# A change to a kernel

A Trainium2 kernel in raw Bass. Each change is traced through the code before it is run; then its result is given, and at the end why.

## The inputs

From the reference program:

~~~python
D_MODEL = 1024
BATCH = 1
SEQ = 1024
DEPTH = 1
ATT_HEADS = 8
ATT_HEAD_DIM = 64
ATT_WIDTH = ATT_HEADS * ATT_HEAD_DIM
Q_BLOCK = 128
CONV_WIDTH = 512
CONV_TAPS = 31
SC_WIDTH = 512
SC_TAPS = 3
N_BRANCH = 3
_IN_SIZES = (ATT_WIDTH, ATT_WIDTH, ATT_WIDTH, ATT_HEADS,
             CONV_WIDTH, CONV_WIDTH, SC_WIDTH, SC_WIDTH, SC_WIDTH)
IN_COLS = sum(_IN_SIZES)
IN_SPLITS = [sum(_IN_SIZES[:i + 1]) for i in range(len(_IN_SIZES) - 1)]
N_EXPERTS = 32
N_GROUPS = 8
EXPERTS_PER_GROUP = N_EXPERTS // N_GROUPS
TOP_K = 2
EXPERT_FF = 512
DISPATCH_BLOCK = 256
DEEPNORM_ALPHA = (2 * DEPTH) ** 0.25
DEEPNORM_BETA = (8 * DEPTH) ** -0.25
LN_EPS = 1e-5
kernel_name = "fox_conformer_shortconv_grouped_moe_deepnorm"
_drawn_inputs = setup_inputs
def setup_inputs(seed: int = 0) -> dict:
    key = jax.random.key(seed)
    ks = jax.random.split(key, 24)
    f32 = jnp.float32
    L, D = DEPTH, D_MODEL
    nrm = lambda k, shape: jax.random.normal(k, shape, f32)
    x = nrm(ks[0], (BATCH, SEQ, D))
    w_in = nrm(ks[1], (L, D, IN_COLS)) * D ** -0.5
    b_forget = 3.0 + 0.1 * nrm(ks[2], (L, ATT_HEADS))
    conv_w = nrm(ks[3], (L, CONV_TAPS, CONV_WIDTH)) * CONV_TAPS ** -0.5
    conv_b = 0.02 * nrm(ks[4], (L, CONV_WIDTH))
    conv_ln_g = 1.0 + 0.02 * nrm(ks[5], (L, CONV_WIDTH))
    conv_ln_b = 0.02 * nrm(ks[6], (L, CONV_WIDTH))
    sc_w = nrm(ks[7], (L, SC_TAPS, SC_WIDTH)) * SC_TAPS ** -0.5
    w_branch = nrm(ks[8], (L, N_BRANCH, ATT_WIDTH, D)) * (ATT_WIDTH ** -0.5 * DEEPNORM_BETA)
    w_gate = nrm(ks[9], (L, N_BRANCH, D, D)) * D ** -0.5
    b_gate = 0.02 * nrm(ks[10], (L, N_BRANCH, D))
    w_out = nrm(ks[11], (L, D, D)) * (D ** -0.5 * DEEPNORM_BETA)
    ln1_g = 1.0 + 0.02 * nrm(ks[12], (L, D))
    ln1_b = 0.02 * nrm(ks[13], (L, D))
    w_up = nrm(ks[14], (L, N_EXPERTS, D, 2 * EXPERT_FF)) * D ** -0.5
    w_down = nrm(ks[15], (L, N_EXPERTS, EXPERT_FF, D)) * (EXPERT_FF ** -0.5 * DEEPNORM_BETA)
    ln2_g = 1.0 + 0.02 * nrm(ks[16], (L, D))
    ln2_b = 0.02 * nrm(ks[17], (L, D))
    w_router = nrm(ks[18], (D, N_EXPERTS)) * D ** -0.5
    b_router = 0.01 * nrm(ks[19], (N_EXPERTS,))
    return {"x": x, "w_in": w_in, "b_forget": b_forget, "conv_w": conv_w,
            "conv_b": conv_b, "conv_ln_g": conv_ln_g, "conv_ln_b": conv_ln_b,
            "sc_w": sc_w, "w_branch": w_branch, "w_gate": w_gate, "b_gate": b_gate,
            "w_out": w_out, "ln1_g": ln1_g, "ln1_b": ln1_b, "w_up": w_up,
            "w_down": w_down, "ln2_g": ln2_g, "ln2_b": ln2_b,
            "w_router": w_router, "b_router": b_router}
def setup_inputs(seed=0):
    import zlib
    import numpy as np
    out = dict(_drawn_inputs(seed))
    spreads = {}
    factors = {'b_forget': 34.808,
     'conv_b': 3.859,
     'conv_ln_g': 4.329,
     'conv_ln_b': 7.729,
     'b_gate': 5.446,
     'ln2_g': 8.203,
     'ln2_b': 8.23}
    for name, (base, spread) in spreads.items():
        noise = np.random.default_rng([zlib.crc32(name.encode()), seed]).standard_normal(out[name].shape)
        drawn = base * np.exp(spread * noise) if base else spread * noise
        out[name] = __import__('jax').numpy.asarray(drawn.astype(out[name].dtype))
    for name, factor in factors.items():
        out[name] = (out[name] * factor).astype(out[name].dtype)
    return out
~~~

## The kernel

This version passes the check below. Parts that the changes do not touch are left out, as marked.

~~~python
import numpy as np
import concourse.bass as bass
from concourse import mybir
from contextlib import ExitStack
FP32 = mybir.dt.float32
FP32R = mybir.dt.float32r
BF16 = mybir.dt.bfloat16
I32 = mybir.dt.int32
ALU = mybir.AluOpType
ACT = mybir.ActivationFunctionType
AX = mybir.AxisListType
P = 128
SEQ = 1024
D = 1024
KT = D // P
TT = SEQ // P
HALF = 512
HEADS, DH = 8, 64
W = 512
CT = W // P
CTAPS, STAPS = 31, 3
NBR = 3
# ... lines 23 to 25 left out
KC = 4
RING = 4
RING5 = 3
ROW_CONVW = 0
ROW_SCW = CTAPS
ROW_CONVB = ROW_SCW + STAPS
ROW_LNG = ROW_CONVB + 1
ROW_LNB = ROW_LNG + 1
ROW_BGATE = ROW_LNB + 1
ROWS = ROW_BGATE + NBR * D // W
NE, NG, EPG, TOPK = 32, 8, 4, 2
FF = 512
NBLK = NE + (SEQ * TOPK) // P
NB1 = NBLK + 1
NO_TOK, NO_ROW = 4 * SEQ, 8 * SEQ
UPT, DNT = D // P, FF // P
XT = UPT + DNT
RRAW, RSPL = 12, 6
ALPHA = 2.0 ** 0.25
EPS = 1e-5
MASKED = -1e30
KB = 1024
PASSES = 3
CONV_LINKS = CTAPS + STAPS
LN_D = 5
KINDS = ("g", "a", "c", "h", "b", "q", "k", "v")
COL = dict(g=G0, a=A0, c=C0, h=H0, b=B0, q=Q0, k=K0, v=V0)
NCH = 2 * len(KINDS)
RAW2 = 16 * CT * NCH // RING
def program(nc, x, w_in, b_forget, conv_w, conv_b, conv_ln_g, conv_ln_b, sc_w,
# ... lines 56 to 59 left out
    def at(name, shape, dtype, kb):
        return nc.alloc_sbuf_tensor_at(name, shape, dtype, offset=base + int(kb * KB))
    def sem(name):
        return ctx.enter_context(nc.semaphore(name))
    with ctx:
        ctx.enter_context(nc.sbuf_tensor("whole_map", [P, 207 * KB // 4], FP32))
# ... lines 66 to 95 left out
        stat = at("stat", [P, 2, 16], FP32, 206.125)
        eps = at("eps", [P, 1], FP32, 206.0625)
# ... lines 98 to 100 left out
        AUG = DH + 2
# ... lines 102 to 122 left out
        x1 = at("x1", [P, D], FP32, 128)
# ... lines 124 to 135 left out
        biota = at("biota", [P, NB1], FP32, 68.75)
        ones_e = at("ones_e", [P, NE], FP32, 69)
        tokm = at("tokm", [P, TT], FP32, 69.125)
        rowm = at("rowm", [P, TOPK, TT], FP32, 69.25)
        iota_p = at("iota_p", [P, P], FP32, 69.5)
        prb = at("prb", [P, TT, NE], FP32, 112)
        p2 = at("p2", [P, TT, NE], FP32, 113)
# ... lines 143 to 154 left out
        gates = at("gates", [P, TOPK, TT], FP32, 125.5)
# ... lines 156 to 159 left out
        bmap = at("bmap", [P, NBLK, NE], FP32, 127)
        by_rank = at("by_rank", [P, TOPK, TT, P], FP32, 48)
        by_blk = at("by_blk", [P, TOPK, TT, NB1], FP32, 56)
        vals = at("vals", [P, TOPK, TT, 3, NB1], FP32, 133)
        expert_i = at("expert_i", [P, NBLK], I32, 203)
        last_i = at("last_i", [P, 1], I32, 203.1875)
        tail_i = at("tail_i", [P, 1], I32, 203.9375)
        tok_tab = at("tok_tab", [P, NB1], I32, 203.21875)
        row_tab = at("row_tab", [P, NB1], I32, 203.4375)
        gate_tab = at("gate_tab", [P, NB1], FP32, 203.65625)
        tok_i = at("tok_i", [P, 1], I32, 203.875)
        row_i = at("row_i", [P, 1], I32, 203.90625)
# ... lines 172 to 178 left out
        ye = at("ye", [P, D], FP32, 76)
        e_first = at("e_first", [P, UPT, D], FP32, 80)
        sil = at("sil", [P, FF], FP32, 112)
        hid = at("hid", [P, FF], FP32, 114)
        e_raw = at("e_raw", [P, RRAW, D], FP32, 144)
        comb = at("comb", [P, TT, D], FP32, 80)
        zout = at("zout", [P, 2, D], FP32, 116)
        lng2 = at("lng2", [P, D], FP32, 124)
        lnb2 = at("lnb2", [P, D], FP32, 128)
        ps = ctx.enter_context(nc.psum_tensor("ps", [P, 8, HALF], FP32))
        forget_d = nc.dram_tensor("forget_d", [HEADS, 2, 2, SEQ], FP32, kind="Internal").ap()
        conv_d = nc.dram_tensor("conv_d", [W, SEQ], FP32, kind="Internal").ap()
        sc_d = nc.dram_tensor("sc_d", [W, SEQ], FP32, kind="Internal").ap()
        x1_d = nc.dram_tensor("x1_d", [SEQ, D], FP32, kind="Internal").ap()
        y_d = nc.dram_tensor("y_d", [TOPK * SEQ, D], FP32, kind="Internal").ap()
        rows_in, wf_in, forget_out = sem("rows_in"), sem("wf_in"), sem("forget_out")
        consts, pads, xt_t, xt_h, xt_l = sem("consts"), sem("pads"), sem("xt_t"), sem("xt_h"), sem("xt_l")
        cols_t, cols_ok, wf_h, wf_l, f_mm, f_act, f_dve = (sem(n) for n in (
# ... lines 197 to 215 left out
        ms_h, ms_l, y_mm, y1_ok, ln6, x1_ok, x1_out = (sem(n) for n in (
            "ms_h", "ms_l", "y_mm", "y1_ok", "ln6", "x1_ok", "x1_out"))
        rt_t1, rt_c, rt_m, rt_lc, rt_mm, lg_ok = (sem(n) for n in ("rt_t1", "rt_c", "rt_m", "rt_lc", "rt_mm", "lg_ok"))
        r_const, r_chain, r_exp, r_sel, r_cnt, r_vals, r_tab, r_done = (sem(n) for n in (
            "r_const", "r_chain", "r_exp", "r_sel", "r_cnt", "r_vals", "r_tab", "r_done"))
        eraw_in = [sem(f"eraw_in{i}") for i in range(RRAW)]
        e_h, e_used = sem("e_h"), sem("e_used")
        e_all = sem("e_all")
        e_l = sem("e_l")
        first_in = [sem(f"first_in{s}") for s in range(UPT)]
        xg_zero, tok_ok, row_ok, xg_in = sem("xg_zero"), sem("tok_ok"), sem("row_ok"), sem("xg_in")
        tx_ok, xe_h, xe_l, sil_ok, hid_ok = sem("tx_ok"), sem("xe_h"), sem("xe_l"), sem("sil_ok"), sem("hid_ok")
        th_ok, ht_h, ht_l, ye_ok, ye_out = sem("th_ok"), sem("ht_h"), sem("ht_l"), sem("ye_ok"), sem("ye_out")
        par9_in, comb_in, comb_s = sem("par9_in"), sem("comb_in"), sem("comb_s")
        add1 = [sem(f"add1_{t}") for t in range(4)]
        add2 = [sem(f"add2_{t}") for t in range(TT)]
        ln9, out_ok, out_dma = sem("ln9"), sem("out_ok"), [sem("out_dma0"), sem("out_dma1")]
        std3, std6, std9 = sem("std3"), sem("std6"), sem("std9")
        passed_sp, passed_pool, passed_dve, passed_pe = (sem(n) for n in ("passed_sp", "passed_pool", "passed_dve", "passed_pe"))
        block = ctx.enter_context(nc.Block())
        def flat(b, n=2):
            return ps[:, b:b + n, :].rearrange("p a b -> p (a b)")
        def tiles(b, n=2):
            return ps[:, b:b + n, :].rearrange("p a (k n) -> p (a k) n", n=P)
        def bank3(t):
            return (4, 5, 0, 1, 2, 3, 6, 7)[t]
        def nkeys(r):
            return 2 * (r // 2) + 2
        @block.sync
        def _(sp):
# ... lines 246 to 306 left out
            sp.dma_start(lng1[:], ln1_g[0].partition_broadcast(P)).then_inc(par6_in, 16)
            sp.dma_start(lnb1[:], ln1_b[0].partition_broadcast(P)).then_inc(par6_in, 16)
            def load(n, s0, src):
                sp.wait_ge(e_l, n + 1)
                sp.dma_start(e_raw[:, s0, :], src).then_inc(eraw_in[s0], 16)
            sp.dma_start(x_res[:], x[0, 0:P, :]).then_inc(xres_in, 16)
            for s in range(XT):
                load(s, s, w_up[0, 1, s * P:(s + 1) * P, :] if s < UPT else w_down[0, 0, (s - UPT) * P:(s - UPT + 1) * P, :])
            sp.wait_ge(x1_ok, 1)
            sp.dma_start(x1_d[0:P, :], x1[:]).then_inc(x1_out, 16)
            with nc.sync.Fori(1, TT) as t:
                sp.wait_ge(y1_ok, t + 1)
                sp.dma_start(x_res[:], x[0, bass.ds(t * P, P), :]).then_inc(xres_in, 16)
                sp.wait_ge(x1_ok, t + 1)
                sp.dma_start(x1_d[bass.ds(t * P, P), :], x1[:]).then_inc(x1_out, 16)
            sp.wait_ge(ms_l, 2 * TT)
            for s in range(UPT):
# ... lines 324 to 326 left out
            def load_step(b, n0):
                up_e = nc.sync.value_load(expert_i[0:1, bass.ds(b, 1)], min_val=0, max_val=NE - 1)
                dn_e = nc.sync.value_load(expert_i[0:1, bass.ds(b - 1, 1)], min_val=0, max_val=NE - 1)
                for s in range(XT):
                    if s < UPT:
                        src = w_up[0, bass.ds(up_e, 1), s * P:(s + 1) * P, :]
                    else:
                        src = w_down[0, bass.ds(dn_e, 1), (s - UPT) * P:(s - UPT + 1) * P, :]
                    load(n0 + s, s, src.rearrange("a p n -> (a p) n"))
            load_step(2, XT)
            sp.dma_start(lng2[:], ln2_g[0].partition_broadcast(P)).then_inc(par9_in, 16)
            sp.dma_start(lnb2[:], ln2_b[0].partition_broadcast(P)).then_inc(par9_in, 16)
            sp.wait_ge(x1_out, 16 * TT)
            sp.dma_start(comb[:], x1_d.rearrange("(t p) n -> p t n", p=P)).then_inc(comb_in, 16)
            with nc.sync.Fori(3, last_b + 1) as b:
                load_step(b, (b - 1) * XT)
            last_e = nc.sync.value_load(expert_i[0:1, bass.ds(last_b, 1)], min_val=0, max_val=NE - 1)
            for s in range(DNT):
                src = w_down[0, bass.ds(last_e, 1), s * P:(s + 1) * P, :]
                load(last_b * XT + s, s, src.rearrange("a p n -> (a p) n"))
            for t in range(TT):
                sp.wait_ge(out_ok, t + 1)
                sp.dma_start(out[0, t * P:(t + 1) * P, :], zout[:, t % 2, :]).then_inc(out_dma[t % 2], 16)
            for u in range(2):
                sp.wait_ge(out_dma[u], 16 * TT // 2)
        @block.gpsimd
        def _(pool):
            pool.sem_inc(qk_l, 1)
            nc.gpsimd.memset(ident[:], 0.0).then_inc(consts, 1)
            nc.gpsimd.memset(mask_b[:, 0:P], 0.0).then_inc(consts, 1)
            nc.gpsimd.memset(mask_b[:, P:2 * P], MASKED).then_inc(consts, 1)
            pool.wait_ge(consts, 3)
            nc.gpsimd.affine_select(out=ident[:], in_=ident[:], compare_op=ALU.not_equal, fill=1.0,
# ... lines 360 to 370 left out
            with nc.gpsimd.Fori(0, HEADS // 2) as i:
                for u in range(2):
                    pool.wait_ge(qk_h, 2 * i + u + 1)
                    nc.gpsimd.tensor_tensor(qk_lo[:, u], qk_raw[:], qk_hi[:, u], ALU.subtract).then_inc(qk_l, 1)
            pool.wait_ge(merge_ok, NBR * KT + 1)
            pool.wait_ge(wo_l, KT)
            def steps(dst, pattern, base, channel_multiplier):
                nc.gpsimd.iota(dst, pattern, base=base, channel_multiplier=channel_multiplier,
                               allow_small_or_imprecise_dtypes=True).then_inc(r_const, 1)
            steps(kneg[:], [[0, TT], [0, NG], [-1, EPG]], EPG, 0)
            steps(gneg[:], [[0, TT], [-1, NG]], NG, 0)
            steps(thr[:], [[0, NE], [P, TT - 1]], P, 0)
            steps(biota[:], [[1, NB1]], 0, 0)
            steps(iota_p[:], [[1, P]], 0, 0)
            steps(tokm[:], [[P, TT]], -NO_TOK, 1)
            steps(rowm[:], [[SEQ, TOPK], [P, TT]], -NO_ROW, 1)
            nc.gpsimd.memset(one_b[:], 1.0).then_inc(r_const, 1)
            nc.gpsimd.memset(ones_e[:], 1.0).then_inc(r_const, 1)
            pool.wait_ge(r_const, 9)
            nc.gpsimd.affine_select(out=tri_b[:], in_=one_b[:], compare_op=ALU.is_ge, fill=0.0,
                                    base=-1, pattern=[[1, P]], channel_multiplier=-1).then_inc(r_const, 1)
            def gather(b):
                if not isinstance(b, int) or b > 0:
                    pool.wait_ge(xg_in, 16 * b)
                    pool.sem_inc(passed_pool, 1)
                nc.gpsimd.tensor_copy(tok_i[:], tok_tab[:, bass.ds(b, 1)]).then_inc(tok_ok, 1)
                pool.wait_ge(tok_ok, b + 1)
                pool.wait_ge(tx_ok, b + 1)
                pool.sem_inc(passed_pool, 1)
                nc.gpsimd.indirect_dma_start(out=xg[:], out_offset=None, in_=x1_d,
                                             in_offset=bass.IndirectOffsetOnAxis(ap=tok_i[:], axis=0),
                                             bounds_check=SEQ - 1, oob_is_err=False).then_inc(xg_in, 16)
            def scatter(b1):
                if not isinstance(b1, int):
                    pool.wait_ge(ye_out, 16 * (b1 - 1))
                    pool.sem_inc(passed_pool, 1)
                nc.gpsimd.tensor_copy(row_i[:], row_tab[:, bass.ds(b1 - 1, 1)]).then_inc(row_ok, 1)
                pool.wait_ge(row_ok, b1)
                pool.wait_ge(ye_ok, b1 + 1)
                pool.sem_inc(passed_pool, 1)
                nc.gpsimd.indirect_dma_start(out=y_d, out_offset=bass.IndirectOffsetOnAxis(ap=row_i[:], axis=0),
                                             in_=ye[:], in_offset=None,
                                             bounds_check=TOPK * SEQ - 1, oob_is_err=False).then_inc(ye_out, 16)
            pool.wait_ge(r_vals, 1)
            pool.wait_ge(y_mm, TT)
            pool.wait_ge(r_tab, 1)
            nc.gpsimd.memset(xg[:], 0.0).then_inc(xg_zero, 1)
            pool.wait_ge(x1_out, 16 * TT)
            pool.wait_ge(xg_zero, 1)
            pool.wait_ge(r_done, 1)
            tail = nc.gpsimd.value_load(tail_i[0:1, 0:1], min_val=NE - 3, max_val=NBLK - 3)
            for b in range(3):
                gather(b)
            pool.wait_ge(comb_in, 16)
            nc.gpsimd.tensor_scalar(comb[:], comb[:], ALPHA, None, ALU.mult).then_inc(comb_s, 1)
            gather(3)
            scatter(1)
            gather(4)
            with nc.gpsimd.Fori(5, tail + 4) as b:
                scatter(b - 3)
                gather(b)
            for k in range(3):
                scatter(tail + 1 + k)
            pool.wait_ge(ye_out, 16 * (tail + 3))
            pool.wait_ge(comb_s, 1)
            pool.sem_inc(passed_pool, 1)
            def add(k, t, done):
                row = k * SEQ + t * P
                pool.dma_start(comb[:, t, :], y_d[row:row + P, :], accum_op=ALU.add).then_inc(done, 16)
            for t in range(TT + 1):
                if t < TT:
                    add(0, t, add1[t % 4])
                if t >= 1:
                    pool.wait_ge(add1[(t - 1) % 4], 16 * ((t - 1) // 4 + 1))
                    add(1, t - 1, add2[t - 1])
        @block.tensor
        def _(pe):
            def product(o, terms, nk, cut, start, stop):
                for k in nk:
                    for n, (st, mv) in enumerate(terms):
                        for h, c0, c1 in cut:
                            last = nc.tensor.matmul(o(h, c1 - c0), st(k), mv(k, c0, c1),
                                                    start=start and k == nk[0] and n == 0,
                                                    stop=h in stop and k == nk[-1] and n == PASSES - 1)
                return last
            HALVES = ((0, 0, HALF), (1, HALF, 2 * HALF))
# ... lines 457 to 518 left out
            def transpose_p(i, t):
                n = i * 2 * TT + t
                pe.wait_ge(norm_ok, n + 1)
                pe.wait_ge(pt_l, n + 1)
                for k in range(nkeys(t % TT)):
                    last = nc.tensor.transpose(tiles(4)[:, k, :], prob[:, t % 2, k * P:(k + 1) * P], ident[:])
                last.then_inc(t_ok, 1)
# ... lines 526 to 590 left out
            def route_x(t):
                pe.wait_ge(x1_ok, t + 1)
                pe.wait_ge(rt_c, t + 1)
                for k in range(KT):
                    last = nc.tensor.transpose(tiles(4)[:, k, :], x1[:, k * P:(k + 1) * P], ident[:])
                last.then_inc(rt_t1, 1)
            def route_mm(t):
                pe.wait_ge(rt_c, t + 2)
                for k in range(KT):
                    last = nc.tensor.matmul(ps[0:NE, 7, 0:P], w_rt[:, k, :], x1t[:, k, :], start=k == 0, stop=k == KT - 1)
                last.then_inc(rt_m, 1)
            def route_t(t):
                pe.wait_ge(rt_lc, t + 1)
                pe.wait_ge(lg_ok, t + 1)
                pe.sem_inc(passed_pe, 1)
                nc.tensor.transpose(ps[:, 6, 0:NE], lg_t[:], ident[0:NE, 0:NE]).then_inc(rt_mm, 1)
            SPLIT = 6
# ... lines 608 to 621 left out
            route_mm(TT - 1)
            route_t(TT - 1)
            pe.wait_ge(r_sel, 1)
            pe.wait_ge(r_const, 10)
            selv = sel_b[:].rearrange("p t e -> p (t e)")
            nc.tensor.matmul(ps[:, 0, 0:TT * NE], tri_b[:], selv, start=True, stop=True)
            nc.tensor.matmul(ps[:, 1, 0:TT * NE], one_b[:], selv, start=True, stop=True).then_inc(r_cnt, 1)
            pe.wait_ge(r_vals, 1)
            for k in range(TOPK):
                for t in range(TT):
                    last = nc.tensor.matmul(ps[:, 7, 0:3 * NB1], by_rank[:, k, t, :], vals[:, k, t].rearrange("p c b -> p (c b)"),
                                            start=k == 0 and t == 0, stop=k == TOPK - 1 and t == TT - 1)
            last.then_inc(r_tab, 1)
            def weights(n, s0, stat, s, banks, nk):
                pe.wait_ge(e_all, n + 1)
                sh, sl = stat
                for m, (st, w) in enumerate(((sh, e_hi), (sh, e_lo), (sl, e_hi))):
                    for h in range(2):
                        last = nc.tensor.matmul(ps[:, banks + h, :], st[:, s, :], w[:, s0 % RSPL, h * HALF:(h + 1) * HALF],
                                                start=s == 0 and m == 0, stop=s == nk - 1 and m == PASSES - 1)
                last.then_inc(e_used, 1)
            def transpose_x(b):
                pe.wait_ge(xg_in, 16 * (b + 1))
                for k in range(KT):
                    last = nc.tensor.transpose(tiles(4)[:, k, :], xg[:, k * P:(k + 1) * P], ident[:])
                last.then_inc(tx_ok, 1)
            def transpose_h(b):
                pe.wait_ge(hid_ok, b + 1)
                for k in range(DNT):
                    last = nc.tensor.transpose(ps[:, 6, k * P:(k + 1) * P], hid[:, k * P:(k + 1) * P], ident[:])
                last.then_inc(th_ok, 1)
# ... lines 653 to 680 left out
        def _(act):
# ... lines 682 to 730 left out
            def split_qk(head, u):
                act.wait_ge(qk_in, 48 * (head + 1))
                nc.scalar.activation(qk_hi[:, u], qk_raw[:], ACT.Copy).then_inc(qk_h, 1)
            def exponential(i, g):
                n, cut = i * 2 * TT + g, nkeys(g % TT) * P
                act.wait_ge(max_ok, n + 1)
                nc.scalar.activation(prob[:, g % 2, 0:cut], flat(2 * (g % 2))[:, 0:cut], ACT.Exp,
                                     bias=rmax[:, g % 2:g % 2 + 1], accum_out=rsum[:, g % 2:g % 2 + 1]).then_inc(exp_ok, 1)
            def split_pt(i, t):
                r = t % TT
                act.wait_ge(t_ok, i * 2 * TT + t + 1)
                nc.scalar.activation(pt_hi[:, t // 2 % 2, 0:nkeys(r), (r % 2) * P:(r % 2 + 1) * P], tiles(4)[:, 0:nkeys(r), :],
                                     ACT.Copy).then_inc(pt_h, 1)
            def output(i, t):
                u, r = t // TT, t % TT - 1
                act.wait_ge(o_ok, i * TT + (t + 1) // 2)
                nc.scalar.activation(qkv[u * DH:(u + 1) * DH, bass.ds(i, 1), r * P:(r + 2) * P].rearrange("p a n -> p (a n)"),
                                     ps[u * DH:(u + 1) * DH, 6, 0:2 * P], ACT.Copy).then_inc(o_out, 1)
            def split_v(i, half):
                act.wait_ge(v_t, 2 * i + half + 1)
                nc.scalar.activation(v_hi[:, half * KC:(half + 1) * KC, :], tiles(7, 1), ACT.Copy).then_inc(v_h, 1)
# ... lines 752 to 776 left out
                def chunk(i, c):
                    act.wait_ge(raw_in[c], RAW2 + 16 * (m * KT + i + 1))
                    act.wait_ge(used5, (m * KT + i) * RING5 + c + 1)
                    nc.scalar.activation(w_hi[:, c], w_raw[:, c], ACT.Copy).then_inc(hi5, 1)
                def gate(i):
                    act.wait_ge(used5, (m * KT + i) * RING5 + 2 + RING5)
                    act.wait_ge(merge_ok, m * KT + i + 1)
                    bias = cols[:].rearrange("p r j -> p (r j)")[:, bass.ds(i + (ROW_BGATE + 2 * m) * CT, 1)]
                    nc.scalar.activation(gate_s[:], flat(0), ACT.Sigmoid, bias=bias).then_inc(gate_ok, 1)
# ... lines 786 to 801 left out
            def split_ms(t):
                nc.scalar.activation(ms_hi[:], merged[:, :, bass.ds(t * P, P)], ACT.Copy).then_inc(ms_h, 1)
            def norm6(t):
                act.wait_ge(ln6, LN_D * t + 3)
                nc.scalar.activation(stat[:, 0, 14:15], stat[:, 0, 13:14], ACT.Sqrt, bias=eps[:]).then_inc(std6, 1)
            def copy_x1t(t):
                act.wait_ge(rt_t1, t + 1)
                nc.scalar.activation(x1t[:], tiles(4), ACT.Copy).then_inc(rt_c, 1)
            def split_wo(k):
                act.wait_ge(wo_in[k % 4], 16 * (k // 4 + 1))
                nc.scalar.activation(wo_hi[:, k, :], wo_raw[:, k % 4, :], ACT.Copy).then_inc(wo_h, 1)
# ... lines 813 to 819 left out
            def copy_logits(t):
                act.wait_ge(rt_m, t + 1)
                nc.scalar.activation(lg_t[:], ps[0:NE, 7, 0:P], ACT.Copy).then_inc(rt_lc, 1)
# ... lines 823 to 838 left out
            def split_first(s):
                act.wait_ge(first_in[s], 32)
                act.wait_ge(e_used, s + 1)
                nc.scalar.activation(e_hi[:, s % RSPL, :], e_first[:, s, :], ACT.Copy).then_inc(e_h, 1)
            def split(b, s):
                act.wait_ge(eraw_in[s], 16 * b)
                act.wait_ge(e_used, UPT + (b - 1) * XT + s + 1)
                nc.scalar.activation(e_hi[:, (UPT + s) % RSPL, :], e_raw[:, s, :], ACT.Copy).then_inc(e_h, 1)
            def split_x(b):
                act.wait_ge(tx_ok, b + 2)
                nc.scalar.activation(xe_hi[:], tiles(4), ACT.Copy).then_inc(xe_h, 1)
            def silu(b, n_up):
                act.wait_ge(e_used, n_up + RSPL)
                nc.scalar.activation(sil[:], ps[:, 1, :], ACT.Silu).then_inc(sil_ok, 1)
            def split_h(b):
                act.wait_ge(th_ok, b + 1)
                nc.scalar.activation(ht_hi[:], tiles(6, 1), ACT.Copy).then_inc(ht_h, 1)
            def result(b1, extra=0):
                act.wait_ge(e_used, UPT + b1 * XT + RSPL - extra)
                if not isinstance(b1, int):
                    act.wait_ge(ye_out, 16 * (b1 - 1))
                nc.scalar.activation(ye[:], flat(2), ACT.Copy, scale=gate_tab[:, bass.ds(b1 - 1, 1)]).then_inc(ye_ok, 1)
# ... lines 861 to 885 left out
            split_h(tail + 2)
            result(tail + 3, UPT)
            for t in range(TT):
                st = stat[:, t % 2, :]
                act.wait_ge(ln9, LN_D * t + 3)
                nc.scalar.activation(st[:, 14:15], st[:, 13:14], ACT.Sqrt, bias=eps[:]).then_inc(std9, 1)
        @block.vector
        def _(dve):
            def col(row, j):
                return cols[:].rearrange("p r j -> p (r j)")[:, bass.ds(j + row * CT, 1)]
            class Chain:
                def __init__(self, s, start=0):
                    self.s, self.start, self.n = s, start, 0
                def __call__(self, ins):
                    ins.then_inc(self.s, 1)
                    self.wait()
                def wait(self):
                    self.n += 1
                    dve.wait_ge(self.s, self.start + self.n)
# ... lines 905 to 910 left out
            dve.sem_inc(merge_ok, 1)
            dve.sem_inc(y1_ok, 1)
            dve.sem_inc(lg_ok, 1)
            dve.sem_inc(e_l, RRAW)
            for t in range(TT):
                dve.wait_ge(xt_h, t + 1)
                cut = xt_hi[:, :, t * P:(t + 1) * P]
# ... lines 918 to 980 left out
            def maximum(i, g):
                dve.wait_ge(s_ok, i * 2 * TT + g + 1)
                nc.vector.tensor_reduce(rmax[:, g % 2:g % 2 + 1], flat(2 * (g % 2))[:, 0:nkeys(g % TT) * P], AX.X, ALU.max,
                                        negate=True).then_inc(max_ok, 1)
            def normalize(i, g):
                n = i * 2 * TT + g
                dve.wait_ge(exp_ok, n + 1)
                nc.vector.reciprocal(rinv[:, g % 2:g % 2 + 1], rsum[:, g % 2:g % 2 + 1]).then_inc(inv_ok, 1)
                dve.wait_ge(inv_ok, n + 1)
                cut = prob[:, g % 2, 0:nkeys(g % TT) * P]
                nc.vector.tensor_scalar(cut, cut, rinv[:, g % 2:g % 2 + 1], None, ALU.mult).then_inc(norm_ok, 1)
            def split_pt(i, t):
                r = t % TT
                dve.wait_ge(pt_h, i * 2 * TT + t + 1)
                cut = (slice(None), t // 2 % 2, slice(0, nkeys(r)), slice((r % 2) * P, (r % 2 + 1) * P))
                nc.vector.tensor_tensor(pt_lo[cut], tiles(4)[:, 0:nkeys(r), :], pt_hi[cut], ALU.subtract).then_inc(pt_l, 1)
            def split_v(i, half):
                dve.wait_ge(v_h, 2 * i + half + 1)
                cut = (slice(None), slice(half * KC, (half + 1) * KC))
                nc.vector.tensor_tensor(v_lo[cut], tiles(7, 1), v_hi[cut], ALU.subtract).then_inc(v_l, 1)
# ... lines 1001 to 1015 left out
            def split_wo(k):
                dve.wait_ge(wo_h, k + 1)
                nc.vector.tensor_tensor(wo_lo[:, k, :], wo_raw[:, k % 4, :], wo_hi[:, k, :], ALU.subtract).then_inc(wo_l, 1)
            def split5(m, i, c):
                dve.wait_ge(hi5, (m * KT + i) * RING5 + c + 1)
                nc.vector.tensor_tensor(w_lo[:, c], w_raw[:, c], w_hi[:, c], ALU.subtract).then_inc(lo5, 1)
# ... lines 1022 to 1049 left out
            def split_ms(t):
                dve.wait_ge(ms_h, t + 1)
                for k in (0, KC):
                    nc.vector.tensor_tensor(ms_lo[:, k:k + KC], merged[:, k:k + KC, bass.ds(t * P, P)], ms_hi[:, k:k + KC],
                                            ALU.subtract).then_inc(ms_l, 1)
            def centre(src, st, gain, link, std, count):
                link(nc.vector.bn_stats(st[:, 0:6], src[:, 0:HALF]))
                nc.vector.bn_stats(st[:, 6:12], src[:, HALF:D]).then_inc(link.s, 1)
                link.wait()
                dve.sem_inc(passed_dve, 1)
                link(nc.vector.bn_aggr(st[:, 12:14], st[:, 0:12]))
                link(nc.vector.scalar_tensor_tensor(src, src, st[:, 12:13], gain, ALU.subtract, ALU.mult))
                dve.wait_ge(std, count)
                link(nc.vector.reciprocal(st[:, 14:15], st[:, 14:15]))
            def residual(t):
                dve.wait_ge(y_mm, t + 1)
                dve.wait_ge(xres_in, 16 * (t + 1))
                nc.vector.scalar_tensor_tensor(y1[:], x_res[:], ALPHA, flat(0), ALU.mult, ALU.add).then_inc(y1_ok, 1)
                dve.wait_ge(y1_ok, t + 2)
            def norm6(t, x1_used):
                link = Chain(ln6, LN_D * t)
                centre(y1[:], stat[:, 0, :], lng1[:], link, std6, t + 1)
                assert link.n == LN_D
                if x1_used:
                    dve.wait_ge(rt_t1, t)
                    dve.wait_ge(x1_out, 16 * t)
                nc.vector.scalar_tensor_tensor(x1[:], y1[:], stat[:, 0, 14:15], lnb1[:], ALU.mult, ALU.add).then_inc(x1_ok, 1)
            def take_logits(t):
                dve.wait_ge(rt_mm, t + 1)
                nc.vector.tensor_tensor(logits[:, bass.ds(t, 1), :].rearrange("p a n -> p (a n)"), ps[:, 6, 0:NE],
                                        b_rt[:], ALU.add).then_inc(lg_ok, 1)
# ... lines 1081 to 1099 left out
            take_logits(TT - 1)
            link = Chain(r_chain)
            dve.wait_ge(lg_ok, TT + 1)
            dve.wait_ge(r_const, 10)
            def wide(v, n):
                return v.unsqueeze(len(v.shape)).to_broadcast(list(v.shape) + [n])
            def groups(v):
                return v[:].rearrange("p t (g e) -> p t g e", e=EPG)
            V = nc.vector
# ... lines 1109 to 1164 left out
            def by_tile(v):
                return v.unsqueeze(1).to_broadcast([P, TT, NE])
# ... lines 1167 to 1176 left out
            for k in range(TOPK):
                link(V.tensor_tensor(by_rank[:, k], iota_p[:].unsqueeze(1).to_broadcast([P, TT, P]), wide(rank_f[:, k, :], P), ALU.is_equal))
                link(V.tensor_tensor(by_blk[:, k], biota[:].unsqueeze(1).to_broadcast([P, TT, NB1]), wide(blk_f[:, k, :], NB1), ALU.is_equal))
                for c, v in enumerate((tokm[:], rowm[:, k, :], gates[:, k, :])):
                    link(V.tensor_tensor(vals[:, k, :, c, :], by_blk[:, k], wide(v, NB1), ALU.mult))
            dve.sem_inc(r_vals, 1)
            link(V.tensor_scalar(inc32, upto, float(NE), None, ALU.add))
            dve.wait_ge(x1_out, 16 * TT)
            link(V.tensor_tensor(bmap[:], wide(biota[:, 0:NBLK], NE), inc32.unsqueeze(1).to_broadcast([P, NBLK, NE]), ALU.is_ge))
            link(V.tensor_reduce(rt_u[:].rearrange("p t e -> p (t e)")[:, 0:NBLK], bmap[:], AX.X, ALU.add))
            link(V.scalar_tensor_tensor(rt_t[:].rearrange("p t e -> p (t e)")[:, 0:NBLK], biota[:, 0:NBLK], float(NE), biota[:, 0:NBLK], ALU.is_lt, ALU.mult))
            link(V.tensor_tensor(rt_u[:].rearrange("p t e -> p (t e)")[:, 0:NBLK], rt_u[:].rearrange("p t e -> p (t e)")[:, 0:NBLK],
                                 rt_t[:].rearrange("p t e -> p (t e)")[:, 0:NBLK], ALU.add))
            link(V.tensor_scalar(expert_i[:], rt_u[:].rearrange("p t e -> p (t e)")[:, 0:NBLK], float(NE - 1), None, ALU.min))
            dve.wait_ge(r_tab, 1)
            tab = ps[:, 7, 0:3 * NB1].rearrange("p (c b) -> p c b", c=3)
            link(V.tensor_scalar(tok_tab[:], tab[:, 0, :], float(NO_TOK), None, ALU.add))
            link(V.tensor_scalar(row_tab[:], tab[:, 1, :], float(NO_ROW), None, ALU.add))
            link(V.tensor_copy(gate_tab[:], tab[:, 2, :]))
            dve.sem_inc(r_done, 1)
            def split_first(s):
                dve.wait_ge(e_h, s + 1)
                nc.vector.tensor_tensor(e_lo[:, s % RSPL, :], e_first[:, s, :], e_hi[:, s % RSPL, :], ALU.subtract).then_inc(e_all, 1)
            def split(n, s):
                dve.wait_ge(e_h, UPT + n + 1)
                sp_ = (UPT + s) % RSPL
                nc.vector.tensor_tensor(e_lo[:, sp_, :], e_raw[:, s, :], e_hi[:, sp_, :], ALU.subtract).then_inc(e_all, 1)
                dve.wait_ge(e_all, UPT + n + 1)
                dve.sem_inc(e_l, 1)
            def split_x(b):
                dve.wait_ge(xe_h, b + 1)
                nc.vector.tensor_tensor(xe_lo[:], tiles(4), xe_hi[:], ALU.subtract).then_inc(xe_l, 1)
            def hidden(b):
                dve.wait_ge(sil_ok, b + 1)
                nc.vector.tensor_tensor(hid[:], ps[:, 0, :], sil[:], ALU.mult).then_inc(hid_ok, 1)
            def split_h(b):
                dve.wait_ge(ht_h, b + 1)
                nc.vector.tensor_tensor(ht_lo[:], tiles(6, 1), ht_hi[:], ALU.subtract).then_inc(ht_l, 1)
# ... lines 1215 to 1229 left out
            for s in range(DNT):
                split(last_b * XT + s, s)
            split_h(last_b)
            dve.wait_ge(par9_in, 32)
            for t in range(TT):
                dve.wait_ge(add2[t], 16)
                centre(comb[:, t, :], stat[:, t % 2, :], lng2[:], Chain(ln9, LN_D * t), std9, t + 1)
                if t >= 2:
                    dve.wait_ge(out_dma[t % 2], 16 * (t // 2))
                nc.vector.scalar_tensor_tensor(zout[:, t % 2, :], comb[:, t, :], stat[:, t % 2, 14:15], lnb2[:],
                                               ALU.mult, ALU.add).then_inc(out_ok, 1)
_INS = ["x", "w_in", "b_forget", "conv_w", "conv_b", "conv_ln_g", "conv_ln_b", "sc_w", "w_branch", "w_gate",
        "b_gate", "w_out", "ln1_g", "ln1_b", "w_up", "w_down", "ln2_g", "ln2_b", "w_router", "b_router"]
def kernel(**inputs):
    import concourse.bacc as bacc
    from concourse.bass_utils import run_bass_kernel_spmd
    nc = bacc.Bacc("TRN2", target_bir_lowering=False, num_devices=1)
    arrays = {"in_" + n: np.ascontiguousarray(inputs[n]) for n in _INS}
    args = [nc.dram_tensor(n, a.shape, mybir.dt.from_np(a.dtype), kind="ExternalInput").ap() for n, a in arrays.items()]
    out = nc.dram_tensor("out_0", (1, SEQ, D), FP32, kind="ExternalOutput").ap()
    program(nc, *args, out)
    return run_bass_kernel_spmd(nc, [arrays], core_ids=[0]).results[0]["out_0"]
~~~

## The check

Each version is built for the chip and then run in the instruction-level simulator with its race detector on. The run must end, and the outputs must be finite and agree with the reference within bounds. A version can fail by a data race, a semaphore race, a deadlock, NaN or inf, wrong values, a read of memory that it has not written, or a refusal by the build. The simulator fills memory that was never written with NaN and refuses most reads of bytes that still belong to an earlier tile. The race detector takes semaphore waits and drains, with what follows from them, as order. Queue order serves between TensorE's matmuls and transposes, except in the row-tile case below; on another engine it does not order a compute instruction's write after an earlier compute instruction's read, whatever the distance. It also counts as data races, when nothing orders them, two engines on one PSUM bank and 32-partition quadrant, reads included; two matmuls from different row tiles of one tiling mode into one bank and quadrant; and two Pool instructions in which different Q7 cores both read or both write the same 16 partitions, the cores being counted from each operand's start partition. A wait on an engine's compute instruction covers its earlier compute instructions. Most reads of SBUF or PSUM bytes last written under another tensor's name are refused, padding included.

## Change 1, to the kernel above

~~~diff
--- before.py
+++ after.py
@@ -37,7 +37,7 @@
 FF = 512
 NBLK = NE + (SEQ * TOPK) // P
 NB1 = NBLK + 1
-NO_TOK, NO_ROW = 4 * SEQ, 8 * SEQ
+NO_TOK = 4 * SEQ
 UPT, DNT = D // P, FF // P
 XT = UPT + DNT
 RRAW, RSPL = 12, 6
@@ -136,7 +136,6 @@
         biota = at("biota", [P, NB1], FP32, 68.75)
         ones_e = at("ones_e", [P, NE], FP32, 69)
         tokm = at("tokm", [P, TT], FP32, 69.125)
-        rowm = at("rowm", [P, TOPK, TT], FP32, 69.25)
         iota_p = at("iota_p", [P, P], FP32, 69.5)
         prb = at("prb", [P, TT, NE], FP32, 112)
         p2 = at("p2", [P, TT, NE], FP32, 113)
@@ -160,12 +159,11 @@
         bmap = at("bmap", [P, NBLK, NE], FP32, 127)
         by_rank = at("by_rank", [P, TOPK, TT, P], FP32, 48)
         by_blk = at("by_blk", [P, TOPK, TT, NB1], FP32, 56)
-        vals = at("vals", [P, TOPK, TT, 3, NB1], FP32, 133)
+        vals = at("vals", [P, TOPK, TT, 2, NB1], FP32, 133)
         expert_i = at("expert_i", [P, NBLK], I32, 203)
         last_i = at("last_i", [P, 1], I32, 203.1875)
         tail_i = at("tail_i", [P, 1], I32, 203.9375)
         tok_tab = at("tok_tab", [P, NB1], I32, 203.21875)
-        row_tab = at("row_tab", [P, NB1], I32, 203.4375)
         gate_tab = at("gate_tab", [P, NB1], FP32, 203.65625)
         tok_i = at("tok_i", [P, 1], I32, 203.875)
         row_i = at("row_i", [P, 1], I32, 203.90625)
@@ -181,8 +179,11 @@
         sil = at("sil", [P, FF], FP32, 112)
         hid = at("hid", [P, FF], FP32, 114)
         e_raw = at("e_raw", [P, RRAW, D], FP32, 144)
-        comb = at("comb", [P, TT, D], FP32, 80)
-        zout = at("zout", [P, 2, D], FP32, 116)
+        x1_scaled = at("x1_scaled", [P, D], FP32, 192)
+        zin = at("zin", [P, TT, D], FP32, 80)
+        zout = at("zout", [P, 4, D], FP32, 144)
+        zsq = at("zsq", [P, D], FP32, 160)
+        zst = at("zst", [P, TT, 16], FP32, 164)
         lng2 = at("lng2", [P, D], FP32, 124)
         lnb2 = at("lnb2", [P, D], FP32, 128)
         ps = ctx.enter_context(nc.psum_tensor("ps", [P, 8, HALF], FP32))
@@ -190,7 +191,7 @@
         conv_d = nc.dram_tensor("conv_d", [W, SEQ], FP32, kind="Internal").ap()
         sc_d = nc.dram_tensor("sc_d", [W, SEQ], FP32, kind="Internal").ap()
         x1_d = nc.dram_tensor("x1_d", [SEQ, D], FP32, kind="Internal").ap()
-        y_d = nc.dram_tensor("y_d", [TOPK * SEQ, D], FP32, kind="Internal").ap()
+        z_d = nc.dram_tensor("z_d", [SEQ, D], FP32, kind="Internal").ap()
         rows_in, wf_in, forget_out = sem("rows_in"), sem("wf_in"), sem("forget_out")
         consts, pads, xt_t, xt_h, xt_l = sem("consts"), sem("pads"), sem("xt_t"), sem("xt_h"), sem("xt_l")
         cols_t, cols_ok, wf_h, wf_l, f_mm, f_act, f_dve = (sem(n) for n in (
@@ -221,15 +222,14 @@
         eraw_in = [sem(f"eraw_in{i}") for i in range(RRAW)]
         e_h, e_used = sem("e_h"), sem("e_used")
         e_all = sem("e_all")
-        e_l = sem("e_l")
         first_in = [sem(f"first_in{s}") for s in range(UPT)]
         xg_zero, tok_ok, row_ok, xg_in = sem("xg_zero"), sem("tok_ok"), sem("row_ok"), sem("xg_in")
         tx_ok, xe_h, xe_l, sil_ok, hid_ok = sem("tx_ok"), sem("xe_h"), sem("xe_l"), sem("sil_ok"), sem("hid_ok")
         th_ok, ht_h, ht_l, ye_ok, ye_out = sem("th_ok"), sem("ht_h"), sem("ht_l"), sem("ye_ok"), sem("ye_out")
-        par9_in, comb_in, comb_s = sem("par9_in"), sem("comb_in"), sem("comb_s")
-        add1 = [sem(f"add1_{t}") for t in range(4)]
-        add2 = [sem(f"add2_{t}") for t in range(TT)]
-        ln9, out_ok, out_dma = sem("ln9"), sem("out_ok"), [sem("out_dma0"), sem("out_dma1")]
+        par9_in, x1s_ok, z_init = sem("par9_in"), sem("x1s_ok"), sem("z_init")
+        z_in = [sem(f"z_in{t}") for t in range(TT)]
+        z_sum, z_mean, z_var, ln9 = sem("z_sum"), sem("z_mean"), sem("z_var"), sem("ln9")
+        out_ok, out_dma = sem("out_ok"), [sem(f"out_dma{u}") for u in range(4)]
         std3, std6, std9 = sem("std3"), sem("std6"), sem("std9")
         passed_sp, passed_pool, passed_dve, passed_pe = (sem(n) for n in ("passed_sp", "passed_pool", "passed_dve", "passed_pe"))
         block = ctx.enter_context(nc.Block())
@@ -307,7 +307,8 @@
             sp.dma_start(lng1[:], ln1_g[0].partition_broadcast(P)).then_inc(par6_in, 16)
             sp.dma_start(lnb1[:], ln1_b[0].partition_broadcast(P)).then_inc(par6_in, 16)
             def load(n, s0, src):
-                sp.wait_ge(e_l, n + 1)
+                if not isinstance(n, int) or n >= RRAW:
+                    sp.wait_ge(e_all, n + 1)
                 sp.dma_start(e_raw[:, s0, :], src).then_inc(eraw_in[s0], 16)
             sp.dma_start(x_res[:], x[0, 0:P, :]).then_inc(xres_in, 16)
             for s in range(XT):
@@ -336,19 +337,20 @@
             load_step(2, XT)
             sp.dma_start(lng2[:], ln2_g[0].partition_broadcast(P)).then_inc(par9_in, 16)
             sp.dma_start(lnb2[:], ln2_b[0].partition_broadcast(P)).then_inc(par9_in, 16)
-            sp.wait_ge(x1_out, 16 * TT)
-            sp.dma_start(comb[:], x1_d.rearrange("(t p) n -> p t n", p=P)).then_inc(comb_in, 16)
             with nc.sync.Fori(3, last_b + 1) as b:
                 load_step(b, (b - 1) * XT)
             last_e = nc.sync.value_load(expert_i[0:1, bass.ds(last_b, 1)], min_val=0, max_val=NE - 1)
             for s in range(DNT):
                 src = w_down[0, bass.ds(last_e, 1), s * P:(s + 1) * P, :]
                 load(last_b * XT + s, s, src.rearrange("a p n -> (a p) n"))
+            sp.wait_ge(ye_out, 16 * (last_b + 1))
+            for t in range(TT):
+                sp.dma_start(zin[:, t, :], z_d[t * P:(t + 1) * P, :]).then_inc(z_in[t], 16)
             for t in range(TT):
                 sp.wait_ge(out_ok, t + 1)
-                sp.dma_start(out[0, t * P:(t + 1) * P, :], zout[:, t % 2, :]).then_inc(out_dma[t % 2], 16)
-            for u in range(2):
-                sp.wait_ge(out_dma[u], 16 * TT // 2)
+                sp.dma_start(out[0, t * P:(t + 1) * P, :], zout[:, t % 4, :]).then_inc(out_dma[t % 4], 16)
+            for u in range(4):
+                sp.wait_ge(out_dma[u], 16 * TT // 4)
         @block.gpsimd
         def _(pool):
             pool.sem_inc(qk_l, 1)
@@ -383,12 +385,18 @@
             steps(biota[:], [[1, NB1]], 0, 0)
             steps(iota_p[:], [[1, P]], 0, 0)
             steps(tokm[:], [[P, TT]], -NO_TOK, 1)
-            steps(rowm[:], [[SEQ, TOPK], [P, TT]], -NO_ROW, 1)
             nc.gpsimd.memset(one_b[:], 1.0).then_inc(r_const, 1)
             nc.gpsimd.memset(ones_e[:], 1.0).then_inc(r_const, 1)
-            pool.wait_ge(r_const, 9)
+            pool.wait_ge(r_const, 8)
             nc.gpsimd.affine_select(out=tri_b[:], in_=one_b[:], compare_op=ALU.is_ge, fill=0.0,
                                     base=-1, pattern=[[1, P]], channel_multiplier=-1).then_inc(r_const, 1)
+            with nc.gpsimd.Fori(0, TT) as t:
+                pool.wait_ge(x1_ok, t + 1)
+                pool.wait_ge(z_init, 16 * t)
+                pool.sem_inc(passed_pool, 1)
+                nc.gpsimd.tensor_scalar(x1_scaled[:], x1[:], ALPHA, None, ALU.mult).then_inc(x1s_ok, 1)
+                pool.wait_ge(x1s_ok, t + 1)
+                pool.dma_start(z_d[bass.ds(t * P, P), :], x1_scaled[:]).then_inc(z_init, 16)
             def gather(b):
                 if not isinstance(b, int) or b > 0:
                     pool.wait_ge(xg_in, 16 * b)
@@ -404,13 +412,13 @@
                 if not isinstance(b1, int):
                     pool.wait_ge(ye_out, 16 * (b1 - 1))
                     pool.sem_inc(passed_pool, 1)
-                nc.gpsimd.tensor_copy(row_i[:], row_tab[:, bass.ds(b1 - 1, 1)]).then_inc(row_ok, 1)
+                nc.gpsimd.tensor_copy(row_i[:], tok_tab[:, bass.ds(b1 - 1, 1)]).then_inc(row_ok, 1)
                 pool.wait_ge(row_ok, b1)
                 pool.wait_ge(ye_ok, b1 + 1)
                 pool.sem_inc(passed_pool, 1)
-                nc.gpsimd.indirect_dma_start(out=y_d, out_offset=bass.IndirectOffsetOnAxis(ap=row_i[:], axis=0),
-                                             in_=ye[:], in_offset=None,
-                                             bounds_check=TOPK * SEQ - 1, oob_is_err=False).then_inc(ye_out, 16)
+                nc.gpsimd.indirect_dma_start(out=z_d, out_offset=bass.IndirectOffsetOnAxis(ap=row_i[:], axis=0),
+                                             in_=ye[:], in_offset=None, compute_op=ALU.add,
+                                             bounds_check=SEQ - 1, oob_is_err=False).then_inc(ye_out, 16)
             pool.wait_ge(r_vals, 1)
             pool.wait_ge(y_mm, TT)
             pool.wait_ge(r_tab, 1)
@@ -421,8 +429,7 @@
             tail = nc.gpsimd.value_load(tail_i[0:1, 0:1], min_val=NE - 3, max_val=NBLK - 3)
             for b in range(3):
                 gather(b)
-            pool.wait_ge(comb_in, 16)
-            nc.gpsimd.tensor_scalar(comb[:], comb[:], ALPHA, None, ALU.mult).then_inc(comb_s, 1)
+            pool.wait_ge(z_init, 16 * TT)
             gather(3)
             scatter(1)
             gather(4)
@@ -431,18 +438,6 @@
                 gather(b)
             for k in range(3):
                 scatter(tail + 1 + k)
-            pool.wait_ge(ye_out, 16 * (tail + 3))
-            pool.wait_ge(comb_s, 1)
-            pool.sem_inc(passed_pool, 1)
-            def add(k, t, done):
-                row = k * SEQ + t * P
-                pool.dma_start(comb[:, t, :], y_d[row:row + P, :], accum_op=ALU.add).then_inc(done, 16)
-            for t in range(TT + 1):
-                if t < TT:
-                    add(0, t, add1[t % 4])
-                if t >= 1:
-                    pool.wait_ge(add1[(t - 1) % 4], 16 * ((t - 1) // 4 + 1))
-                    add(1, t - 1, add2[t - 1])
         @block.tensor
         def _(pe):
             def product(o, terms, nk, cut, start, stop):
@@ -622,18 +617,18 @@
             route_mm(TT - 1)
             route_t(TT - 1)
             pe.wait_ge(r_sel, 1)
-            pe.wait_ge(r_const, 10)
+            pe.wait_ge(r_const, 9)
             selv = sel_b[:].rearrange("p t e -> p (t e)")
             nc.tensor.matmul(ps[:, 0, 0:TT * NE], tri_b[:], selv, start=True, stop=True)
             nc.tensor.matmul(ps[:, 1, 0:TT * NE], one_b[:], selv, start=True, stop=True).then_inc(r_cnt, 1)
             pe.wait_ge(r_vals, 1)
             for k in range(TOPK):
                 for t in range(TT):
-                    last = nc.tensor.matmul(ps[:, 7, 0:3 * NB1], by_rank[:, k, t, :], vals[:, k, t].rearrange("p c b -> p (c b)"),
+                    last = nc.tensor.matmul(ps[:, 7, 0:2 * NB1], by_rank[:, k, t, :], vals[:, k, t].rearrange("p c b -> p (c b)"),
                                             start=k == 0 and t == 0, stop=k == TOPK - 1 and t == TT - 1)
             last.then_inc(r_tab, 1)
             def weights(n, s0, stat, s, banks, nk):
-                pe.wait_ge(e_all, n + 1)
+                pe.wait_ge(e_all, RRAW - UPT + n + 1)
                 sh, sl = stat
                 for m, (st, w) in enumerate(((sh, e_hi), (sh, e_lo), (sl, e_hi))):
                     for h in range(2):
@@ -886,9 +881,15 @@
             split_h(tail + 2)
             result(tail + 3, UPT)
             for t in range(TT):
-                st = stat[:, t % 2, :]
-                act.wait_ge(ln9, LN_D * t + 3)
-                nc.scalar.activation(st[:, 14:15], st[:, 13:14], ACT.Sqrt, bias=eps[:]).then_inc(std9, 1)
+                st = zst[:, t, :]
+                act.wait_ge(z_in[t], 16)
+                nc.scalar.activation(zsq[:], zin[:, t, :], ACT.Copy, accum_out=st[:, 0:1]).then_inc(z_sum, 1)
+                act.wait_ge(z_sum, t + 1)
+                nc.scalar.activation(st[:, 1:2], st[:, 0:1], ACT.Copy, scale=-1.0 / D).then_inc(z_mean, 1)
+                act.wait_ge(z_mean, t + 1)
+                nc.scalar.activation(zsq[:], zin[:, t, :], ACT.Square, bias=st[:, 1:2], accum_out=st[:, 2:3]).then_inc(z_var, 1)
+                act.wait_ge(z_var, t + 1)
+                nc.scalar.activation(st[:, 3:4], st[:, 2:3], ACT.Sqrt, scale=1.0 / D, bias=eps[:]).then_inc(std9, 1)
         @block.vector
         def _(dve):
             def col(row, j):
@@ -911,7 +912,7 @@
             dve.sem_inc(merge_ok, 1)
             dve.sem_inc(y1_ok, 1)
             dve.sem_inc(lg_ok, 1)
-            dve.sem_inc(e_l, RRAW)
+            dve.sem_inc(e_all, RRAW - UPT)
             for t in range(TT):
                 dve.wait_ge(xt_h, t + 1)
                 cut = xt_hi[:, :, t * P:(t + 1) * P]
@@ -1073,6 +1074,7 @@
                 if x1_used:
                     dve.wait_ge(rt_t1, t)
                     dve.wait_ge(x1_out, 16 * t)
+                    dve.wait_ge(x1s_ok, t)
                 nc.vector.scalar_tensor_tensor(x1[:], y1[:], stat[:, 0, 14:15], lnb1[:], ALU.mult, ALU.add).then_inc(x1_ok, 1)
             def take_logits(t):
                 dve.wait_ge(rt_mm, t + 1)
@@ -1100,7 +1102,7 @@
             take_logits(TT - 1)
             link = Chain(r_chain)
             dve.wait_ge(lg_ok, TT + 1)
-            dve.wait_ge(r_const, 10)
+            dve.wait_ge(r_const, 9)
             def wide(v, n):
                 return v.unsqueeze(len(v.shape)).to_broadcast(list(v.shape) + [n])
             def groups(v):
@@ -1177,11 +1179,12 @@
             for k in range(TOPK):
                 link(V.tensor_tensor(by_rank[:, k], iota_p[:].unsqueeze(1).to_broadcast([P, TT, P]), wide(rank_f[:, k, :], P), ALU.is_equal))
                 link(V.tensor_tensor(by_blk[:, k], biota[:].unsqueeze(1).to_broadcast([P, TT, NB1]), wide(blk_f[:, k, :], NB1), ALU.is_equal))
-                for c, v in enumerate((tokm[:], rowm[:, k, :], gates[:, k, :])):
+                for c, v in enumerate((tokm[:], gates[:, k, :])):
                     link(V.tensor_tensor(vals[:, k, :, c, :], by_blk[:, k], wide(v, NB1), ALU.mult))
             dve.sem_inc(r_vals, 1)
             link(V.tensor_scalar(inc32, upto, float(NE), None, ALU.add))
             dve.wait_ge(x1_out, 16 * TT)
+            dve.wait_ge(x1s_ok, TT)
             link(V.tensor_tensor(bmap[:], wide(biota[:, 0:NBLK], NE), inc32.unsqueeze(1).to_broadcast([P, NBLK, NE]), ALU.is_ge))
             link(V.tensor_reduce(rt_u[:].rearrange("p t e -> p (t e)")[:, 0:NBLK], bmap[:], AX.X, ALU.add))
             link(V.scalar_tensor_tensor(rt_t[:].rearrange("p t e -> p (t e)")[:, 0:NBLK], biota[:, 0:NBLK], float(NE), biota[:, 0:NBLK], ALU.is_lt, ALU.mult))
@@ -1189,10 +1192,9 @@
                                  rt_t[:].rearrange("p t e -> p (t e)")[:, 0:NBLK], ALU.add))
             link(V.tensor_scalar(expert_i[:], rt_u[:].rearrange("p t e -> p (t e)")[:, 0:NBLK], float(NE - 1), None, ALU.min))
             dve.wait_ge(r_tab, 1)
-            tab = ps[:, 7, 0:3 * NB1].rearrange("p (c b) -> p c b", c=3)
+            tab = ps[:, 7, 0:2 * NB1].rearrange("p (c b) -> p c b", c=2)
             link(V.tensor_scalar(tok_tab[:], tab[:, 0, :], float(NO_TOK), None, ALU.add))
-            link(V.tensor_scalar(row_tab[:], tab[:, 1, :], float(NO_ROW), None, ALU.add))
-            link(V.tensor_copy(gate_tab[:], tab[:, 2, :]))
+            link(V.tensor_copy(gate_tab[:], tab[:, 1, :]))
             dve.sem_inc(r_done, 1)
             def split_first(s):
                 dve.wait_ge(e_h, s + 1)
@@ -1201,8 +1203,6 @@
                 dve.wait_ge(e_h, UPT + n + 1)
                 sp_ = (UPT + s) % RSPL
                 nc.vector.tensor_tensor(e_lo[:, sp_, :], e_raw[:, s, :], e_hi[:, sp_, :], ALU.subtract).then_inc(e_all, 1)
-                dve.wait_ge(e_all, UPT + n + 1)
-                dve.sem_inc(e_l, 1)
             def split_x(b):
                 dve.wait_ge(xe_h, b + 1)
                 nc.vector.tensor_tensor(xe_lo[:], tiles(4), xe_hi[:], ALU.subtract).then_inc(xe_l, 1)
@@ -1230,14 +1230,17 @@
             for s in range(DNT):
                 split(last_b * XT + s, s)
             split_h(last_b)
+            link = Chain(ln9)
             dve.wait_ge(par9_in, 32)
             for t in range(TT):
-                dve.wait_ge(add2[t], 16)
-                centre(comb[:, t, :], stat[:, t % 2, :], lng2[:], Chain(ln9, LN_D * t), std9, t + 1)
-                if t >= 2:
-                    dve.wait_ge(out_dma[t % 2], 16 * (t // 2))
-                nc.vector.scalar_tensor_tensor(zout[:, t % 2, :], comb[:, t, :], stat[:, t % 2, 14:15], lnb2[:],
-                                               ALU.mult, ALU.add).then_inc(out_ok, 1)
+                st, z = zst[:, t, :], zout[:, t % 4, :]
+                if t >= 4:
+                    dve.wait_ge(out_dma[t % 4], 16)
+                dve.wait_ge(z_mean, t + 1)
+                link(nc.vector.scalar_tensor_tensor(z, zin[:, t, :], st[:, 1:2], lng2[:], ALU.add, ALU.mult))
+                dve.wait_ge(std9, t + 1)
+                link(nc.vector.reciprocal(st[:, 4:5], st[:, 3:4]))
+                nc.vector.scalar_tensor_tensor(z, z, st[:, 4:5], lnb2[:], ALU.mult, ALU.add).then_inc(out_ok, 1)
 _INS = ["x", "w_in", "b_forget", "conv_w", "conv_b", "conv_ln_g", "conv_ln_b", "sc_w", "w_branch", "w_gate",
         "b_gate", "w_out", "ln1_g", "ln1_b", "w_up", "w_down", "ln2_g", "ln2_b", "w_router", "b_router"]
 def kernel(**inputs):
~~~

### Trace

1. The hunks, in order.
   - Constants and layout: `NO_ROW`, `rowm`, `row_tab` go. `vals` has 2 channels instead of 3. `comb` goes; `x1_scaled` (192 KB), `zin` (80), `zout` with 4 slots (144), `zsq` (160) and `zst` (164) come.
   - DRAM and semaphores: `y_d` becomes `z_d` [SEQ, D]. `e_l`, `comb_in`, `comb_s`, `add1`, `add2` go; `x1s_ok`, `z_init`, `z_in`, `z_sum`, `z_mean`, `z_var` and two more `out_dma` come.
   - SP: `load` waits on `e_all`; `zin` loads; output over 4 slots.
   - Pool: `r_const` 8; a loop filling `z_d`; scatter uses `tok_tab` with `compute_op=ALU.add`; the add loop goes.
   - PE: `r_const` 9, `2 * NB1`, an `e_all` offset.
   - ACT: statistics by accumulators.
   - DVE: start value of `e_all`, `x1s_ok` waits, two-channel tables, a new closing norm.

2. Semaphore count. Removed: 1 + 2 + 4 + 8 = 15. Added: `x1s_ok`, `z_init`, 8 `z_in`, `z_sum`, `z_mean`, `z_var`, 2 `out_dma` = 15. The total is unchanged.

3. Does `e_all` still guard the ring? DVE starts it at RRAW - UPT = 4. `split_first(s)` brings it to 5 + s; the eighth gives 12. `split(n, s)` brings it to 13 + n.
   - Load 12 waits for 13, met by split 0, which read slot 0. Load 13 waits for 14. In a middle step, load n waits for n + 1, met by split n - 12, the same slot.
   - Loads 0 to 11 are Python ints and skip the wait; formerly it was satisfied by the plain `sem_inc(e_l, RRAW)`, so no reader was protected by it.
   - ACT also reads `e_raw`: the DVE split waits on `e_h`, so `e_all` carries that read too.
   - PE waits for 4 + n + 1: n = 0 gives 5, matching the first `split_first`. All increments come from DVE, the start value ahead of the rest.

4. `r_const`: six `steps` plus two memsets = 8, then the select makes 9. Pool waits for 8; PE and DVE wait for 9. Consistent in the printed lines.

5. The Pool loop. t=0: `wait_ge(x1_ok, 1)`, `z_init >= 0`, multiply, `x1s_ok` = 1, wait for 1, DMA. t=1: waits `z_init >= 16`, so `x1_scaled` is overwritten only after the first store. t=7: `z_init >= 112`. Only one store is in flight at each wait, so the Trainium skill's warning (DMA page) about two DMAs sharing one completion semaphore does not bite.
   - Is `x1` overwritten under Pool's read? `norm6(t)` gains `dve.wait_ge(x1s_ok, t)`, so writing row t follows Pool's read of row t-1.
   - The last row: `bmap` occupies 127 to 133 KB (48*32*4 = 6144 B), over `x1` at 128 to 132. The added `dve.wait_ge(x1s_ok, TT)` stands before its write.
   - Deadlock? Pool depends on `x1_ok` and its own DMAs only; its constants were already signalled, and its next wait, `r_vals`, is later for everyone.

6. `x1_scaled` at 192 to 196 KB: `e_raw` ends at 144 + 48 = 192 and `expert_i` begins at 203, so the printed names do not touch it. Tensors placed in left-out lines are not visible; nothing is concluded from them.

7. The accumulating scatter. The skill's DMA page says duplicated indices in one accumulating scatter lose addends, and that accumulates over the same bytes must wait for one another.
   - Within one DMA: a block belongs to one expert, and a token selects two different experts, so a token occurs at most once per block. Empty slots: the matmul gives 0, plus `NO_TOK` gives 4096, above `bounds_check=SEQ - 1`; dropped.
   - Between DMAs: `scatter(1)` is preceded by `pool.wait_ge(z_init, 16 * TT)`. In the loop, b=5 gives b1=2, waiting `ye_out >= 16`; b=6 gives b1=3, waiting 32. The closing ones have b1 = tail+1..tail+3, expressions rather than ints, so they wait 16*tail and up. Every accumulate follows the full completion of the one before.
   - It is issued from Pool, the engine to which the DMA page assigns accumulation. fp32 on both sides, no cast.
   - Is an index stale? `row_i` is rewritten only after the former scatter's `ye_out`, and `row_ok` is waited on before use. `tok_tab` column b1-1 is the column that gather used for the block.

8. Two-channel tables: rhs width 98 columns of bank 7, `tab` cut with c=2, channel 0 tokens, channel 1 gates, as `enumerate((tokm[:], gates[:, k, :]))` writes them. `vals` shrinks, and both columns are fully written before `r_vals`.

9. Does SP read `z_d` too early? It waits `ye_out >= 16 * (last_b + 1)`. ACT ends with `split_h(tail + 2)`, DVE with `split_h(last_b)`, so last_b = tail + 2 and the threshold is 16*(tail+3), the number of scatters. `z_init` is covered because Pool waited on it before the first scatter.

10. Do the new buffers overwrite live ones? `zin` spans 80 to 112 KB, the bytes of `e_first`, read by ACT and DVE long before. `zout` covers `e_raw` slots 0 to 3, `zsq` slot 4, `zst` slot 5. DVE's own read of slots 0 to 3 in the final splits needs more than queue order: split raises `e_all`, PE waits and raises `e_used`, ACT `result(tail + 3)` waits on it and raises `ye_ok`, Pool scatters, SP waits on `ye_out` and loads `zin`, ACT waits on `z_in` and raises `z_mean`, and DVE waits `z_mean` before its first `zout` write. ACT's writes of `zsq` and `zst` follow `z_in` on the same chain. Slots 4 and 5 were last read a step earlier.

11. ACT statistics, t=0: Copy into `zsq` with sum to column 0, wait `z_sum` 1; column 1 = -sum/1024, wait `z_mean` 1; Square of z - mean into `zsq`, sum to column 2, wait `z_var` 1; column 3 = sqrt(sum/1024 + eps). At t=1 the Copy rewrites `zsq` after the `z_var` wait. Each column is written before it is read. ACT accumulates along the free axis for any function, and here the pointer biases are on Square and Sqrt and the scales are immediates, so the operands are legal.

12. DVE norm, t=0: (z + (-mean)) * lng2 after `z_mean`, link waits `ln9` 1; reciprocal after `std9`, `ln9` 2; then times 1/std plus `lnb2`. At t=4 slot 0 waits `out_dma[0] >= 16`; t=7 slot 3 the same. SP ends on 16*8//4 = 32 for each slot. `par9_in` 32 covers both parameters. The algebra equals the layer norm.

13. Forecast: it should pass. The riskiest new access is the repeated read-modify-write of `z_d`; `pool.wait_ge(ye_out, 16 * (b1 - 1))` closes it between scatters and `pool.wait_ge(z_init, 16 * TT)` before the first. The remaining doubt is the placement of `x1_scaled` against tensors not printed.

Verdict before the run: it passes the check (chance of passing: 77 in 100).

### Result

The version passed the check. It also gave the right result on a Trainium2 chip.

## Why change 1 passed

A near version failed with a data race:

~~~text
RaceCondition: Single-core race (core 0)
WRITE(bmap_141) without proper synchronization with prior op READ(x1_105) which is Pool instruction #54, but this WRITE is only synchronized with Pool instructions through #52.
Prior Instruction I-997 :  PL TensorScalarPtr out=[dt.float32@x1_scaled_164_set:[[1024, 128], [1, 1024]]] in=[dt.float32@x1_105_set:[[1024, 128], [1, 1024]], 1.189207115002721] op0=AluOpType.mult reverse0=False op1=AluOpType.bypass reverse1=False apply_transpose=False is_tensor_scalar_addr=False is_scalar_tensor_tensor=False is_tensor_tensor_scan=False negate_second_output=False  update:S[x1s_ok]++1
[cut]
~~~

From that version to this one:

~~~diff
--- before.py
+++ after.py
@@ -1185,4 +1185,5 @@
             link(V.tensor_scalar(inc32, upto, float(NE), None, ALU.add))
             dve.wait_ge(x1_out, 16 * TT)
+            dve.wait_ge(x1s_ok, TT)
             link(V.tensor_tensor(bmap[:], wide(biota[:, 0:NBLK], NE), inc32.unsqueeze(1).to_broadcast([P, NBLK, NE]), ALU.is_ge))
             link(V.tensor_reduce(rt_u[:].rearrange("p t e -> p (t e)")[:, 0:NBLK], bmap[:], AX.X, ALU.add))
~~~

The change gives `x1` a new reader: Pool's `tensor_scalar(x1_scaled[:], x1[:], ALPHA, ...)`. `x1` holds 128 to 132 KB, and `bmap`, at 127 KB with 48 * 32 * 4 = 6144 bytes per partition, runs to 133 KB, over all of it. So DVE's write of `bmap` must follow Pool's last read of `x1`, that of row tile 7.

The old line `dve.wait_ge(x1_out, 16 * TT)` covers only SP's stores of `x1` to `x1_d`. In `norm6`, `dve.wait_ge(x1s_ok, t)` reaches at most 7 at the last tile, so it covers tiles 0 to 6. The eighth read is closed by `dve.wait_ge(x1s_ok, TT)` before `bmap`: each multiply increments `x1s_ok` once, so 8 means that all have completed.

The near version lacks just that line. Its message names WRITE(`bmap_141`) against the read of `x1_105` by Pool instruction #54, whose update is `x1s_ok`, with DVE synchronized with Pool only through #52. That two-instruction shortfall fits one trip of the loop, likely the last. The rule, that a write needs a wait on an earlier read by another engine, comes from the message and the check; the overlap comes from the printed offsets.

The trace in hindsight. The forecast was right. Step 5 decided it: it puts `bmap` over `x1` and names `dve.wait_ge(x1s_ok, TT)` as the guard, which is the line the near version lacks. Step 13 nevertheless ranks `z_d` as the riskiest access.

Step 2 is right: "Removed: 1 + 2 + 4 + 8 = 15" and "Added: ... = 15". The removed semaphores are `e_l`, `comb_in`, `comb_s`, four `add1` and eight `add2`, 15 in all; the added are `x1s_ok`, `z_init`, eight `z_in`, `z_sum`, `z_mean`, `z_var` and two more `out_dma`, 2 + 8 + 3 + 2 = 15. The sums therefore stand.

Steps 9 and 10 rest partly on left-out loop code. The pass settles step 6's doubt about `x1_scaled` for the simulator; the chip run gave right values.

To carry over. When a change adds an engine as a reader of a buffer, check every later write to those bytes, including writes under another tensor's name at an overlapping offset, for a wait that counts the new reader's last trip.
